# A change to a kernel

A Trainium2 kernel in raw Bass. Each change is traced through the code before it is run; then its result is given, and at the end why.

## The inputs

From the reference program:

~~~python
D_MODEL = 1024
BATCH = 1
SEQ = 256
DEPTH = 2
N_MIXERS = 2
D_PLE = 256
D_FF = 2816
RMS_EPS = 1e-6
SSD_EXPAND = 2
SSD_D_INNER = SSD_EXPAND * D_MODEL
SSD_HEAD_DIM = 64
SSD_HEADS = SSD_D_INNER // SSD_HEAD_DIM
SSD_GROUPS = 8
SSD_D_STATE = 128
SSD_CONV = 5
SSD_CHUNK = 128
SSD_BC = SSD_GROUPS * SSD_D_STATE
SSD_CONV_DIM = SSD_D_INNER + 4 * SSD_BC
SSD_IN_DIM = SSD_D_INNER + SSD_CONV_DIM + 2 * SSD_HEADS
GRID_W = 64
NA_HEAD_DIM = 64
NA_HEADS = D_MODEL // NA_HEAD_DIM
NA_WIN_ROWS = 8
NA_WIN_COLS = 16
NA_QBLOCK_COLS = 16
NA_KBLOCK_COLS = NA_QBLOCK_COLS + NA_WIN_COLS
NA_RPB_ROWS = 2 * NA_WIN_ROWS - 1
NA_RPB_COLS = 2 * NA_WIN_COLS - 1
N_SSD_LAYERS = (DEPTH + 1) // 2
N_NA_LAYERS = DEPTH // 2
DEPTH_2 = 1
HEAD_DIM = 64
N_HEADS_SB = 8
N_HEADS_FOX = 8
N_HEADS_MOBA = 8
BRANCH_WIDTH = 8 * HEAD_DIM
N_BRANCH = 3
D_FF_2 = 4 * D_MODEL
Q_BLOCK = 128
MOBA_BLOCK = 256
MOBA_TOPK = 3
MOBA_Q_CHUNK = 32
NEG_INF = -1e30
FORGET_BIAS_INIT = 2.0
def setup_inputs(seed=0):
    out = dict(first_inputs(seed))
    for name, value in second_inputs(seed + 1).items():
        if name != "x":
            out[name + "_2"] = value
    return out
def setup_inputs(seed=0):
    import zlib
    import numpy as np
    out = dict(_drawn_inputs(seed))
    spreads = {}
    factors = {'ffn1_norm': 4.668,
     'ffn2_norm': 7.13,
     'ple_norm': 27.648,
     'ple_post_norm': 21.557,
     'ssd_d': 7.285,
     'ssd_norm': 4.05,
     'na_q_norm': 24.889,
     'na_k_norm': 28.426,
     'na_rpb': 64.0,
     'norm_mix_2': 7.272,
     'norm_mlp_2': 17.704,
     'norm_final_2': 7.432,
     'b_forget_2': 2.8}
    for name, (base, spread) in spreads.items():
        noise = np.random.default_rng([zlib.crc32(name.encode()), seed]).standard_normal(out[name].shape)
        drawn = base * np.exp(spread * noise) if base else spread * noise
        out[name] = __import__('jax').numpy.asarray(drawn.astype(out[name].dtype))
    for name, factor in factors.items():
        out[name] = (out[name] * factor).astype(out[name].dtype)
    return out
~~~

## The kernel

This version passes the check below. Parts that the changes do not touch are left out, as marked.

~~~python
from contextlib import ExitStack
import numpy as np
import concourse.bass as bass
from concourse import mybir
F32 = mybir.dt.float32
F32R = mybir.dt.float32r
ALU = mybir.AluOpType
ACT = mybir.ActivationFunctionType
AX = mybir.AxisListType.X
P = 128
D = 1024
EPS = 1e-6
BIG = 1e30
NRAW, NSPL = 4, 3
TILE = 2048
C_ID, C_U, C_LO, C_SU, C_SL, C_NLO = (128 * i for i in range(6))
C_REL = 768
C_CM = C_REL + 384
C_NA = C_CM + 128
C_ONE = C_NA + 64
C_NEG = C_ONE + 1
C_HALF = C_NEG + 1
NCST = C_HALF + 2
NORMS = ["ffn1_norm", "mix_norm", "ffn2_norm", "ple_norm"]
PR_N = 0
PR_MIX2, PR_MLP2 = 64, 72
PR_SSD = 80
PR_CW = 96
PR_CB = PR_CW + 240
PR_QN = PR_CB + 48
PR_KN = PR_QN + 1
NPRM = PR_KN + 1
# ... lines 33 to 53 left out
class Queue:
    def __init__(self, name):
        self.name, self.items, self.count = name, [], 0
    def __call__(self, fn, *waits, inc=True):
        self.items.append((fn, [w for w in waits if w is not None], inc))
        if inc:
            self.count += 1
        return (self.name, self.count)
    def emit(self, eng, sems):
        met = {}
        for fn, waits, inc in self.items:
            for name, value in waits:
                if met.get(name, 0) < value:
                    eng.wait_ge(sems[name], value)
                    met[name] = value
            done = fn()
            if inc:
                done.then_inc(sems[self.name], 1)
def program(nc, dr, mem, banks, order):
    T, V, A, G = Queue("T"), Queue("V"), Queue("A"), Queue("G")
    S, AD = Queue("S"), A
    sems_used = {}
    found = []
    def mm(out, lhsT, rhs, *w, start, stop, inc=False, skip=False):
        return T(lambda: nc.tensor.matmul(out, lhsT, rhs, start=start, stop=stop, skip_group_check=skip), *w, inc=inc)
    def tr(out, in_, *w, inc=False):
        return T(lambda: nc.tensor.transpose(out, in_, ident), *w, inc=inc)
    def act(out, in_, func, *w, **kw):
        return A(lambda: nc.scalar.activation(out, in_, func, **kw), *w)
    def tt(q, out, a, b, op, *w):
        e = nc.vector if q is V else nc.gpsimd
        return q(lambda: e.tensor_tensor(out, a, b, op), *w)
    def ts(q, out, a, s1, s2, op0, op1, *w):
        e = nc.vector if q is V else nc.gpsimd
        if op1 is None:
            return q(lambda: e.tensor_scalar(out, a, s1, None, op0), *w)
        return q(lambda: e.tensor_scalar(out, a, s1, s2, op0, op1), *w)
    def stt(out, a, s, b, op0, op1, *w):
        return V(lambda: nc.vector.scalar_tensor_tensor(out, a, s, b, op0, op1), *w)
    def f(x):
        return x.bitcast(F32)
    def dma(q, name, out, in_, *w):
        e = nc.sync if q is S else nc.scalar if q is A else nc.gpsimd
        sems_used[name] = sems_used.get(name, 0) + 16
        q(lambda: e.dma_start(out, in_).then_inc(dr["sems"][name], 16), *w, inc=False)
        return (name, sems_used[name])
    cst, prm, hwb = mem["cst"], mem["prm"], mem["hwb"]
# ... lines 101 to 106 left out
    half = cst[:, C_HALF:C_HALF + 2]
    U, LO = cst[:, C_U:C_U + P], cst[:, C_LO:C_LO + P]
    SU, SL, NLO = cst[:, C_SU:C_SU + P], cst[:, C_SL:C_SL + P], cst[:, C_NLO:C_NLO + P]
    bf = [[] for _ in range(8)]
    class Rot:
        def __init__(self, *ids):
            self.ids, self.i = ids, 0
        def get(self):
            b = self.ids[self.i % len(self.ids)]
            self.i += 1
            return b
    xsrc = dr["x"].rearrange("a (t p) d -> p (a t) d", p=P)
    xin = [dma(S, ("d_x", "d_x1")[t], h[:, t, :], xsrc[:, t, :]) for t in range(2)]
    cin = dma(A, "d_c", cst[:, :], dr["cst"])
# ... lines 121 to 126 left out
    class Stream:
        def __init__(self):
            self.taken = self.split_n = self.dma_n = 0
            self.landed, self.hi_t, self.lo_t, self.rel = {}, {}, {}, {}
            self.pool_lo = False
        def load(self, n):
            if order is None or n >= len(order):
                return
            pieces, a, b = order[n]
            slot = mem["raw"][:, n % NRAW, 0:a * b].rearrange("p (a b) -> p a b", a=a)
            w = [self.hi_t[n - NRAW], self.lo_t[n - NRAW]] if n >= NRAW else []
            c = 0
            for src in pieces:
                wd = src.shape[2]
                tok = dma(S, f"d_w{n % NRAW}", slot[:, :, c:c + wd], src, *w)
                c += wd
            self.landed[n] = tok
        def split(self, n):
            pieces, a, b = order[n]
            raw = mem["raw"][:, n % NRAW, 0:a * b]
            hi, lo = mem["whi"][:, n % NSPL, 0:a * b], mem["wlo"][:, n % NSPL, 0:a * b]
            free = self.rel.get(n - NSPL)
            self.hi_t[n] = act(hi, raw, ACT.Identity, self.landed[n], free)
            self.lo_t[n] = tt(G if self.pool_lo else V, lo, raw, f(hi), ALU.subtract, self.hi_t[n], free)
            self.load(n + NRAW)
        def take(self, pieces, a, b, hold=False):
            n = self.taken
            self.taken += 1
            if order is None:
                found.append((pieces, a, b))
                n = 0
                v = lambda m: mem[m][:, 0, 0:a * b].rearrange("p (a b) -> p a b", a=a)
                return n, v("whi"), v("wlo"), []
            self.ahead(n + NSPL - hold)
            v = lambda m: mem[m][:, n % NSPL, 0:a * b].rearrange("p (a b) -> p a b", a=a)
            return n, v("whi"), v("wlo"), [self.hi_t[n], self.lo_t[n]]
        def ahead(self, n):
            while order is not None and self.split_n < min(n, len(order)):
                self.split(self.split_n)
                self.split_n += 1
        def done(self, n, tok):
            self.rel[n] = tok
    W = Stream()
    def wsrc(w, k0, nk, c0, nc_):
        return w[k0 * P:(k0 + nk) * P, c0:c0 + nc_].rearrange("(k p) c -> p k c", p=P)
    def featmajor(out, hi, lo, j, rhi, rlo, nk, *w):
        for k in range(nk):
            wk = list(w) if k == 0 else []
            mm(out, hi[:, k, j:j + P], rhi[:, k, :], *wk, start=k == 0, stop=False)
            mm(out, hi[:, k, j:j + P], rlo[:, k, :], start=False, stop=False)
            last = mm(out, lo[:, k, j:j + P], rhi[:, k, :], start=False, stop=k == nk - 1, inc=k == nk - 1)
        return last
    def featmajor_first(outs, hi, lo, rhi, rlo, nk, xw, *w):
# ... lines 180 to 186 left out
        toks = []
# ... lines 188 to 191 left out
        return toks
    def tokmajor(outs, hi, lo, xhi, xlo, k0, nk, first, final, *w, xw=None, ends=None):
        last = None
        if ends is not None:
            for t in range(2):
                a = 0
                for c, o in enumerate(outs[t]):
                    z = a + o.shape[1]
                    for k in range(nk):
                        xh, xl = xhi[:, k0 + k, t * P:(t + 1) * P], xlo[:, k0 + k, t * P:(t + 1) * P]
                        wk = list(w) if t + c + k == 0 else []
                        e = k == nk - 1
                        mm(o, xh, hi[:, k, a:z], *wk, xw[k][0] if xw else None, start=first and k == 0, stop=False)
                        mm(o, xh, lo[:, k, a:z], start=False, stop=False)
                        last = mm(o, xl, hi[:, k, a:z], xw[k][1] if xw else None, start=False, stop=final and e, inc=e)
                    ends[t].append(last)
                    a = z
            return last
        order_kt = [(k, t) for k in range(nk) for t in range(2)]
        for i, (k, t) in enumerate(order_kt):
            xh, xl = xhi[:, k0 + k, t * P:(t + 1) * P], xlo[:, k0 + k, t * P:(t + 1) * P]
            nco = len(outs[t])
            wid = [o.shape[1] for o in outs[t]]
            off = [sum(wid[:i]) for i in range(nco)]
            wk = list(w) if i == 0 else []
            wl = []
            if xw is not None:
                wk.append(xw[k][0])
                wl.append(xw[k][1])
            s0 = first and k == 0
            s1 = final and k == nk - 1
            for c in range(nco):
                mm(outs[t][c], xh, hi[:, k, off[c]:off[c] + wid[c]], *(wk if c == 0 else []), start=s0, stop=False)
            for c in range(nco):
                mm(outs[t][c], xh, lo[:, k, off[c]:off[c] + wid[c]], start=False, stop=False)
            for c in range(nco):
                e = k == nk - 1 and t == 1 and c == nco - 1
                last = mm(outs[t][c], xl, hi[:, k, off[c]:off[c] + wid[c]], *wl, start=False, stop=s1, inc=e)
        return last
    ss, ms, rs = st[:, 0:4], st[:, 4:6], st[:, 6:8]
    xn = mem["xn"]
    xnfree = [None]
    def rstd(h_tok):
        out = []
        for t in range(2):
            for c in range(2):
                k = slice(c * 512, (c + 1) * 512)
                a = act(xn[:, t, k], h[:, t, k], ACT.Square, h_tok[t][c], xnfree[0], scale=1.0 / 32, accum_out=ss[:, 2 * t + c:2 * t + c + 1])
            b = ts(V, ms[:, t:t + 1], ss[:, 2 * t:2 * t + 1], ss[:, 2 * t + 1:2 * t + 2], EPS, ALU.add, ALU.add, a)
            out.append(tt(G, rs[:, t:t + 1], ms[:, t:t + 1], half[:, t:t + 1], ALU.pow, b, cin))
        return out
    def parts(b, hi, lo, k0, gcol, *w):
        bank = banks[b]
        src = [bank[:, j * 256:j * 256 + 256] for j in range(2)]
        g = [prm[:, gcol + j:gcol + j + 1] for j in range(2)]
        for j in range(2):
            e1 = act(hi[:, k0 + j, :], src[j], ACT.Identity, *w, scale=g[j])
        toks = []
        for j in range(2):
            e2 = stt(lo[:, k0 + j, :], src[j], g[j], f(hi[:, k0 + j, :]), ALU.mult, ALU.subtract, e1)
            toks.append([e1, e2])
        bf[b] = [e2]
        return toks
    def norm_T(h_tok, gcol, hT_free, bs=(4, 5, 6, 7), ahead=0):
        r = rstd(h_tok)
        last = {}
        for t in range(2):
            x = [ts(V, xn[:, t, c * 512:(c + 1) * 512], h[:, t, c * 512:(c + 1) * 512], rs[:, t:t + 1], None, ALU.mult, None, r[t])
                 for c in range(2)]
            for i, b in enumerate(bs):
                for j in range(2):
                    k = 2 * i + j
                    last[b] = tr(banks[b][:, j * 256 + t * P:j * 256 + t * P + P], xn[:, t, k * P:(k + 1) * P],
                                 x[k // 4], cin, *(bf[b] if t + j == 0 else []), inc=t + j == 2)
        W.ahead(ahead)
        toks = []
        for i, b in enumerate(bs):
            toks += parts(b, hThi, hTlo, 2 * i, gcol + 2 * i, last[b], pin, hT_free)
        xnfree[0] = last[bs[3]]
        return toks
    ftmp, fa = mem["ftmp"], mem["fa"]
    acc = [[banks[4 + 2 * t + c] for c in range(2)] for t in range(2)]
    accb = [[4 + 2 * t + c for c in range(2)] for t in range(2)]
    hT_free = [None]
    aT_free = {}
    fa_free, ft_free = {}, {}
    nchunk = [0]
    def residual(ends, scalar, h_tok, base=4, *w):
        out = [[], []]
        for t in range(2):
            for c in range(2):
                o, k = banks[base + 2 * t + c], slice(c * 512, (c + 1) * 512)
                e = stt(h[:, t, k], o, scalar[t] if isinstance(scalar, list) else scalar, h[:, t, k], ALU.mult, ALU.add,
                        ends[t][c], h_tok[t][c], *w)
                bf[base + 2 * t + c] = [e]
                out[t].append(e)
        return out
    def ffn(h_tok, gcol, w_up, w_down, chunks, gated, after=None, ahead=0):
        xw = norm_T(h_tok, gcol, hT_free[0], (0, 1, 2, 3) if after else (4, 5, 6, 7), ahead)
        aft = after() if after else None
        rot = Rot(0, 1, 2, 3)
        act_tok = {}
        nf = w_down.shape[0]
        for c in range(chunks + 1):
            if c < chunks:
                slot = nchunk[0] % 3
                nchunk[0] += 1
                pe = {}
                bs = [rot.get(), rot.get()]
                for half_ in range(2):
                    col = half_ * nf + c * 256 if gated else (c * 2 + half_) * 256
                    n, hi, lo, w = W.take([wsrc(w_up, 0, 8, col, 256)], 8, 256)
                    outs = []
                    for j in range(2):
                        b, q = (bs[j], half_) if gated else (bs[half_], j)
                        outs.append((b, banks[b][:, q * 256:q * 256 + 256], bf[b] if q == 0 else []))
                    if c + half_ == 0:
                        pe[0, 0], pe[0, 1] = featmajor_first(outs, hi, lo, hThi, hTlo, 8, xw, *w)
                    else:
                        for j, (b, o, bw) in enumerate(outs):
                            pe[half_, j] = featmajor(o, hi, lo, j * P, hThi, hTlo, 8, *w, *bw)
                    W.done(n, pe[half_, 1])
                    hT_free[0] = pe[half_, 1]
                act_tok[c] = []
                if gated:
                    for j in range(2):
                        b, i = bs[j], j
                        e0 = act(ftmp[:, i, :], banks[b][:, 0:256], ACT.Silu, pe[1, j], ft_free.get(i))
                        e1 = tt(V, fa[:, i, 0:256], banks[b][:, 256:512], ftmp[:, i, :], ALU.mult, e0, pe[1, j], fa_free.get(i))
                        ft_free[i] = e1
# ... lines 322 to 338 left out
            if c >= 1:
                p = c - 1
                wid = 1 if gated else 2
                for q in range(wid):
# ... lines 343 to 349 left out
                    fw = sum((bf[b] for bb in accb for b in bb), []) if p == 0 and q == 0 else []
                    ends = [[], []] if fin_ else None
                    last = tokmajor(acc, hi, lo, xh, xl, 0, 2, p == 0 and q == 0, fin_, *w, *fw, xw=act_tok[p][2 * q:2 * q + 2], ends=ends)
                    W.done(n, last)
                aT_free[sl if gated else ("m", p % 2)] = aT_free["last"] = last
        return residual(ends, 0.5 if gated else 1.0, h_tok), aft
    def ple_first(i, free, row_free, base):
        pT, pThi, pTlo, pp, row = (mem[x] for x in (f"pT{i}", f"pThi{i}", f"pTlo{i}", "pp", "row"))
        ld = dma(S, "d_pt", pT[:, :, :], dr["pT"][i], *free)
        lr = dma(S, "d_row", row[:, :], dr["ple_post_norm"][i:i + 1, :].partition_broadcast(P), row_free)
        e1 = act(pThi[:, :, :], pT[:, :, :], ACT.Identity, ld, *free)
        e2 = tt(V, pTlo[:, :, :], pT[:, :, :], f(pThi[:, :, :]), ALU.subtract, e1, *free)
        n, hi, lo, w = W.take([wsrc(dr["ple_w_proj"][i], 0, 2, 0, D)], 2, D)
        outs = [[banks[base + 2 * t + c] for c in range(2)] for t in range(2)]
        fw = sum((bf[base + x] for x in range(4)), [])
        last = tokmajor(outs, hi, lo, pThi, pTlo, 0, 2, True, True, *w, *fw, e1, e2)
        W.done(n, last)
        def after():
            sp, mp, rp = st[:, 8:12], st[:, 12:14], st[:, 14:16]
            for t in range(2):
                for c in range(2):
                    o = pp[:, t, c * 512:(c + 1) * 512]
                    a = act(o, outs[t][c], ACT.Square, last, scale=1.0 / 32, accum_out=sp[:, 2 * t + c:2 * t + c + 1])
                    b = tt(V, o, outs[t][c], row[:, c * 512:(c + 1) * 512], ALU.mult, a, lr)
                    bf[base + 2 * t + c] = [b]
                m = ts(V, mp[:, t:t + 1], sp[:, 2 * t:2 * t + 1], sp[:, 2 * t + 1:2 * t + 2], EPS, ALU.add, ALU.add, a)
                r = tt(G, rp[:, t:t + 1], mp[:, t:t + 1], half[:, t:t + 1], ALU.pow, m)
            return b, r
        return after
    def ple_second(i, h_tok, first):
        pp, sg, rp = mem["pp"], mem["sg"], st[:, 14:16]
        xw = norm_T(h_tok, PR_N + 8 * (4 * i + 3), hT_free[0], (0, 1, 2, 3))
        outs = [[banks[4 + 2 * t + c] for c in range(2)] for t in range(2)]
        out = [[], []]
        for c in range(2):
            for k in range(2):
                n, hi, lo, w = W.take([wsrc(dr["ple_w_gate"][i], 4 * k, 4, c * 512, 512)], 4, 512, c + k == 2)
                fw = bf[4 + c] + bf[6 + c] if k == 0 else []
                ends = [[], []] if k else None
                last = tokmajor([[outs[t][c]] for t in range(2)], hi, lo, hThi, hTlo, 4 * k, 4, k == 0, k == 1, *w, *fw,
                                xw=xw[4 * k:4 * k + 4] if c == 0 else None, ends=ends)
                W.done(n, last)
                hT_free[0] = last
            for t in range(2):
                o = sg[:, t, c * 512:(c + 1) * 512]
                e0 = act(o, outs[t][c], ACT.Sigmoid, ends[t][0])
                bf[4 + 2 * t + c] = [e0]
                e1 = stt(o, o, rp[:, t:t + 1], pp[:, t, c * 512:(c + 1) * 512], ALU.mult, ALU.mult, e0, *first)
                e2 = tt(V, h[:, t, c * 512:(c + 1) * 512], h[:, t, c * 512:(c + 1) * 512], o, ALU.add, e1)
                out[t].append(e2)
        return out
    def ssd(h_tok):
        m = mem
        xs, gate, yThi, yTlo = m["xs"], m["gate"], m["yThi"], m["yTlo"]
        w_in, w_out = dr["ssd_w_in"][0], dr["ssd_w_out"][0]
        dtb, alog, dsk = rows[:, 0:64], rows[:, 64:128], rows[:, 128:160]
        dt, dta, cumk, dtmp = (m["dts"][:, i, :, :] for i in range(4))
        dkd, eoff, dtd, aexp = (m["dts2"][:, i, :] for i in range(4))
        xw = norm_T(h_tok, PR_N + 8 * 1, hT_free[0])
        rot = Rot(0, 1, 2, 3)
        gtok = {}
# ... lines 411 to 423 left out
        n, hi, lo, w = W.take([wsrc(w_in, 0, 8, 8192, 64)], 8, 64)
# ... lines 425 to 427 left out
        for t in range(2):
            e = tt(V, dta[:, t, :], banks[b2[t]][:, 0:64], dtb, ALU.add, last, rin)
            bf[b2[t]] = [e]
        e = act(dtmp, dta, ACT.Abs, e)
# ... lines 432 to 445 left out
        e1 = act(dkd, o[:, 128:192], ACT.Exp, ecum)
        e2 = act(eoff[:, 0:32], o[:, 32:64], ACT.Exp, pe)
# ... lines 448 to 480 left out
        def x_rows(g, es):
            b, sl = trot.get(), [(2 * g) % 4, (2 * g + 1) % 4]
            for j in range(2):
                for t in range(2):
                    pe = tr(banks[b][:, t * 256 + j * P:t * 256 + j * P + P], cv[:, sl[j], t * P:(t + 1) * P],
                            es[j], *(bf[b] if j + t == 0 else []), inc=j + t == 2)
            cv_free[sl[0]] = cv_free[sl[1]] = pe
            e = act(xs[:, g, :, :].rearrange("p t c -> p (t c)"), banks[b][:, :], ACT.Identity, pe)
            bf[b] = [e]
            xtok[g] = e
        late, convd = [], []
        def x_silu():
            if convd:
                g, sl, ev = convd.pop()
                late.append((g, [act(cv[:, sl[j], :], cv[:, sl[j], :], ACT.Silu, ev[j]) for j in range(2)]))
# ... lines 496 to 521 left out
            def after():
                ev = conv(b, [16 + 16 * d + g, 24 + 16 * d + g], [2 * d, 2 * d + 1], pe, True)
                for j in range(2):
                    i = 2 * d + j
                    e1 = act(th[:, i, :], cv[:, i, :], ACT.Tanh, ev[j], th_free.get(i))
                    e2 = stt(bc[:, g % 2, i, :], th[:, i, :], 1.0, cv[:, i, :], ALU.add, ALU.mult, e1, free.get(("bc", g % 2)))
                    cv_free[i] = th_free[i] = e2
                    bctok[g, d] = e2
            return after
        def scaled_x(g):
            hs = lambda x: x.rearrange("p t (h c) -> p t h c", h=4)
            for d in range(2):
                dv = dt[:, :, 32 * d + 4 * g:32 * d + 4 * g + 4].unsqueeze(3).to_broadcast([P, 2, 4, 64])
                tt(G, hs(xd[:, g % 2, d, :, :]), hs(xs[:, g, :, :]), dv, ALU.mult, xtok[g], edt, free.get(("xd", g % 2)))
                dv2 = dtd[:, 32 * d + 4 * g:32 * d + 4 * g + 4].unsqueeze(2).to_broadcast([P, 4, 64])
                e = tt(G, xdd[:, g % 2, d, :].rearrange("p (h c) -> p h c", h=4),
                       xs[:, g, d, :].rearrange("p (h c) -> p h c", h=4), dv2, ALU.mult, edtd, free.get(("xd", g % 2)))
                xdtok[g] = e
            dv = dsk[:, 4 * g:4 * g + 4].unsqueeze(1).unsqueeze(3).to_broadcast([P, 2, 4, 64])
            sktok[g] = tt(G, hs(yt[:, g % 2, :, :]), hs(xs[:, g, :, :]), dv, ALU.mult, rin, free.get(("yt", g % 2)), ygtok[g - 2][1] if g >= 2 else None)
# ... lines 542 to 556 left out
        def products(g):
            B = [bc[:, g % 2, 0, :], bc[:, g % 2, 2, :]]
            C = [bc[:, g % 2, 1, :], bc[:, g % 2, 3, :]]
# ... lines 560 to 604 left out
        def columns_of(g):
            b = rot3.get() if g < 7 else 5
            for j in range(2):
                for t in range(2):
                    pe = tr(banks[b][:, j * 256 + t * P:j * 256 + t * P + P], yt[:, g % 2, t, j * P:(j + 1) * P],
                            ygtok[g][0], *(bf[b] if j + t == 0 else []), inc=j + t == 2)
            free["yt", g % 2] = pe
            for t in range(2):
                e2 = act(sqj[:, g % 2, t, :], yt[:, g % 2, t, :], ACT.Square, ygtok[g][0], ygtok[g - 2][1] if g > 1 else None, accum_out=ssy[:, 2 * g + t:2 * g + t + 1])
            ygtok[g].append(e2)
            ytok[g] = parts(b, yThi, yTlo, 2 * g, PR_SSD + 2 * g, pe, xdtok[g], sktok[g])
# ... lines 616 to 648 left out
        e2 = ygtok[7][1]
# ... lines 650 to 654 left out
    def natt(h_tok, tb_tok):
        m = mem
        qn, v, qT, kT, tb, bm, sr, pt, sq = m["qn"], m["nv"], m["qT"], m["kT"], m["tb"], m["bm"], m["sr"], m["pt"], m["sq"]
# ... lines 658 to 723 left out
        def bias(hd):
            for t in range(2):
                base = tb[:, hd, :]
                ap = list(base.ap)
                win = bass.AP(base.tensor, base.offset + 249 - (3 - 2 * t) * 31, [list(ap[0]), [-31, 4], [-1, 64]])
                bmt[hd] = tt(G, bm[:, hd % 3, t, :].rearrange("p (r c) -> p r c", r=4), win, nam, ALU.add, *tb_tok, cin,
                             free.get(("bm", hd % 3)))
# ... lines 731 to 753 left out
        def stage2(hd):
            i, b = hd % 3, rot.get()
            for kt in range(2):
                for t in range(2):
                    pe = tr(banks[b][:, kt * 256 + t * P:kt * 256 + t * P + P], sr[:, i, t * 256 + kt * P:t * 256 + kt * P + P],
                            state[hd], *(bf[b] if kt + t == 0 else []), inc=kt + t == 2)
            free["sr", i] = pe
            e = act(pt[:, hd % 2, :], banks[b][:, :], ACT.Identity, pe, free.get(("pt", hd % 2)))
            bf[b] = [e]
            state[hd] = e
        def stage3(hd):
            p0 = 64 * (hd % 2)
            if hd % 2 == 0:
                state["o"] = rot.get()
            b = state["o"]
            for kt in range(2):
                pe = mm(banks[b][p0:p0 + 64, 0:256], v[:, kt, hd * 64:hd * 64 + 64], pt[:, hd % 2, kt * 256:kt * 256 + 256],
                        state[hd], vt, *(bf[b] if kt == 0 and hd % 2 == 0 else []), start=kt == 0, stop=kt == 1, inc=kt == 1)
            free["pt", hd % 2] = pe
            if hd % 2:
                k = hd // 2
                e1 = act(oThi[:, k, :], banks[b][:, 0:256], ACT.Identity, pe, hT_free[0])
                e2 = tt(V, oTlo[:, k, :], banks[b][:, 0:256], f(oThi[:, k, :]), ALU.subtract, e1)
                bf[b] = [e1, e2]
                otok[k] = [e1, e2]
# ... lines 779 to 781 left out
        for i in range(18):
            if i < 16:
                if i + 2 < 16:
                    bias(i + 2)
                stage1(i)
            if 1 <= i < 17:
                stage2(i - 1)
            if i >= 2:
                stage3(i - 2)
        out = [[], []]
        for c in range(2):
            bs = [2 * t + c for t in range(2)]
            for k in range(2):
                n, hi, lo, w = W.take([wsrc(w_out, 4 * k, 4, c * 512, 512)], 4, 512, c + k == 2)
                fw = bf[bs[0]] + bf[bs[1]] if k == 0 else []
                ends = [[], []] if k else None
                last = tokmajor([[banks[b]] for b in bs], hi, lo, oThi, oTlo, 4 * k, 4, k == 0, k == 1, *w, *fw,
                                xw=[otok[4 * k + x] for x in range(4)], ends=ends)
                W.done(n, last)
                hT_free[0] = last
            if c:
                first = ple_first(1, [free["q"], free["pt", 0], free["pt", 1]], None, 4)
            for t in range(2):
                e = tt(V, h[:, t, c * 512:(c + 1) * 512], banks[bs[t]], h[:, t, c * 512:(c + 1) * 512], ALU.add, ends[t][0], h_tok[t][c])
                bf[bs[t]] = [e]
                out[t].append(e)
        return out, first
    def three(h_tok):
        m = mem
        qk, v3, gts, s1, s2, ck = m["qk"], m["v3"], m["gts"], m["s1"], m["s2"], m["ckm"]
        lsg, cq, lt = m["lsg"], m["cq"], m["lt"]
        oT = m["oT"]
        w_in = dr["w_in_2"][0]
        xw = norm_T(h_tok, PR_MIX2, hT_free[0])
        rot = Rot(0, 1, 2, 3)
        qktok, vtok = {}, {}
        def qk_tile(col, which, half_):
# ... lines 819 to 826 left out
            W.done(n, pe)
            e = act(qk[:, which, 2 * half_:2 * half_ + 2, :].rearrange("p a b -> p (a b)"), banks[b][:, :], ACT.Identity, pe,
                    scale=0.125 if which % 2 == 0 else 1.0)
            bf[b] = [e]
            qktok[which, 2 * half_] = qktok[which, 2 * half_ + 1] = e
        def v_tiles(col, br):
            b2 = [rot.get(), rot.get()]
            for k in range(2):
                n, hi, lo, w = W.take([wsrc(w_in, 4 * k, 4, col, 512)], 4, 512)
                fw = bf[b2[0]] + bf[b2[1]] if k == 0 else []
                last = tokmajor([[banks[b][:, :]] for b in b2], hi, lo, hThi, hTlo, 4 * k, 4, k == 0, k == 1, *w, *fw)
                W.done(n, last)
            for t in range(2):
                e = act(v3[:, br, t, :], banks[b2[t]][:, :], ACT.Identity, last)
                bf[b2[t]] = [e]
            vtok[br] = e
# ... lines 843 to 848 left out
        n, hi, lo, w = W.take([wsrc(w_in, 0, 8, 3072, 8)], 8, 8)
# ... lines 850 to 868 left out
        def gate_tile(i):
            n, hi, lo, w = W.take([wsrc(w_in, 0, 8, 4616 + i * 256, 256)], 8, 256)
            b = grot.get()
            for j in range(2):
                pe = featmajor(banks[b][:, j * 256:j * 256 + 256], hi, lo, j * P, hThi, hTlo, 8, *w, *(bf[b] if j == 0 else []))
            W.done(n, pe)
            hT_free[0] = pe
            e = act(gts[:, 2 * i:2 * i + 2, :].rearrange("p a b -> p (a b)"), banks[b][:, :], ACT.Identity, pe)
            bf[b] = [e]
            gtok[i] = e
# ... lines 879 to 883 left out
        def two(x):
            ap = list(x.ap)
            return bass.AP(x.tensor, x.offset, [list(ap[0]), [256, 2], [1, P]])
        def qkap(which, hd, lo_, hi_):
            p0 = 64 * (hd % 2)
            return qk[p0:p0 + 64, which, hd // 2, lo_:hi_]
        def scores(br, hd, b):
            w = bf[b] + [qktok[2 * br, hd // 2], qktok[2 * br + 1, hd // 2]]
            q, k = 2 * br, 2 * br + 1
            if br == 0:
                mm(banks[b][:, 0:256], qkap(k, hd, 0, P), qkap(q, hd, 0, 256), *w, start=True, stop=True)
                return mm(banks[b][:, 256:384], qkap(k, hd, P, 256), qkap(q, hd, P, 256), start=False, stop=True, inc=True, skip=True)
            mm(banks[b][:, 0:P], qkap(q, hd, 0, P), qkap(k, hd, 0, P), *w, start=True, stop=True)
            return mm(banks[b][:, P:384], qkap(q, hd, P, 256), qkap(k, hd, 0, 256), start=True, stop=True, inc=True)
# ... lines 898 to 940 left out
        def stage2(n):
            br, i, j = n // 8, n % 3, n % 2
            s, o = s1[:, i, :], s2[:, j, :]
            b, e = state[n]
            if br == 0:
                mm(banks[b][:, 0:256], NLO, s[:, 0:256], e, start=False, stop=False, skip=True)
                mm(banks[b][:, P:256], neg.to_broadcast([P, P]), s[:, 256:384], start=False, stop=False, skip=True)
                pe = mm(banks[b][:, 256:384], NLO, s[:, 256:384], start=False, stop=True, inc=True, skip=True)
                free["s1", i] = pe
                e = ts(V, o, banks[b][:, 0:384], 0.0, None, ALU.min, None, pe, free.get(("s2", j)))
                bf[b] = [e]
                e = act(o, o, ACT.Exp, e)
                e = tt(V, two(o), two(o), SU.unsqueeze(1).to_broadcast([P, 2, P]), ALU.mult, e)
                state[n] = e
                return
            b = arot.get()
            tr(banks[b][:, 0:P], s[:, 0:P], e, *bf[b])
            tr(banks[b][:, P:256], s[:, P:256])
            pe = tr(banks[b][:, 256:384], s[:, 256:384], inc=True)
            free["s1", i] = pe
            e = act(o, banks[b][:, 0:384], ACT.Identity, pe, free.get(("s2", j)))
            bf[b] = [e]
            state[n] = e
        otok = {}
        def stage3(n):
            br, hd, j = n // 8, n % 8, n % 2
            p0 = 64 * (hd % 2)
            if hd % 2 == 0:
                state["o"] = arot.get()
            b = state["o"]
            mm(banks[b][p0:p0 + 64, 0:256], v3[:, br, 0, hd * 64:hd * 64 + 64], s2[:, j, 0:256], state[n], vtok[br],
               *(bf[b] if hd % 2 == 0 else []), start=True, stop=False, skip=True)
            pe = mm(banks[b][p0:p0 + 64, P:256], v3[:, br, 1, hd * 64:hd * 64 + 64], s2[:, j, 256:384], start=False, stop=True, inc=True, skip=True)
            free["s2", j] = pe
            if hd % 2:
                e = act(oT[:, br * 4 + hd // 2, :], banks[b][:, 0:256], ACT.Identity, pe)
                bf[b] = [e]
                otok[br] = e
# ... lines 979 to 994 left out
        for br in range(3):
# ... lines 996 to 999 left out
            lo4 = hTlo[:, sl:sl + 4, :].rearrange("p a b -> p (a b)")
            e1 = act(hi4, o4, ACT.Identity, otok[br], hT_free[0], rel.get(br - 2))
            e2 = tt(V, lo4, o4, f(hi4), ALU.subtract, e1)
            for c in range(2):
                n, hi, lo, w = W.take([wsrc(dr["w_branch_2"][0, br], 0, 4, c * 512, 512)], 4, 512)
                for q in range(4):
# ... lines 1006 to 1010 left out
                    if q % 2:
                        bk = slice(blk - 1, blk + 1)
                        fl = lambda x: x.rearrange("p a b -> p (a b)")
                        gsl = fl(gts[:, br * 8 + blk - 1:br * 8 + blk + 1, :])
# ... lines 1015 to 1019 left out
                        else:
                            e = tt(V, gsl, banks[b][:, :], gsl, ALU.mult, pe, *gw)
                            bf[b] = [e]
                            e = tt(V, fl(mix[:, bk, :]), fl(mix[:, bk, :]), gsl, ALU.add, e, mtok[blk])
                        mtok[blk - 1] = mtok[blk] = e
                        if br == 2:
                            a1 = act(fl(mixhi[:, bk, :]), fl(mix[:, bk, :]), ACT.Identity, e)
                            a2 = tt(V, fl(mixlo[:, bk, :]), fl(mix[:, bk, :]), f(fl(mixhi[:, bk, :])), ALU.subtract, a1)
                            mtok[blk - 1, "s"] = mtok[blk, "s"] = [a1, a2]
                W.done(n, pe)
            rel[br] = pe
        hT_free[0] = pe
        out = [[], []]
        for c in range(2):
            bs = [4 + 2 * t + c for t in range(2)]
            for k in range(2):
                n, hi, lo, w = W.take([wsrc(dr["w_out_2"][0], 4 * k, 4, c * 512, 512)], 4, 512, c + k == 2)
                fw = bf[bs[0]] + bf[bs[1]] if k == 0 else []
                ends = [[], []] if k else None
                last = tokmajor([[banks[b]] for b in bs], hi, lo, mixhi, mixlo, 4 * k, 4, k == 0, k == 1, *w, *fw,
                                xw=[mtok[4 * k + x, "s"] for x in range(4)], ends=ends)
                W.done(n, last)
            for t in range(2):
                e = tt(V, h[:, t, c * 512:(c + 1) * 512], banks[bs[t]], h[:, t, c * 512:(c + 1) * 512], ALU.add, ends[t][0], h_tok[t][c])
                bf[bs[t]] = [e]
                out[t].append(e)
        return out, last
    for n in range(NRAW):
        W.load(n)
    h_tok = [[x, x] for x in xin]
    tb_tok = []
    rp = dr["rpb"]
    for i in range(2):
        base = PR_N + 32 * i
        h_tok, _ = ffn(h_tok, base, dr["ffn1_w_gu"][i], dr["ffn1_w_down"][i], 11, True, ahead=1 - i)
        if i == 0:
            h_tok, first = ssd(h_tok)
        else:
            h_tok, first = natt(h_tok, tb_tok)
        h_tok, first = ffn(h_tok, base + 16, dr["ffn2_w_gu"][i], dr["ffn2_w_down"][i], 11, True, first)
        if i == 0:
            for half_ in range(2):
                src = bass.AP(rp.tensor, 464 - 249 - 15 - (4 - half_) * 31, [[1, 64], [465, 16], [1, 250]])
                tb_tok = [dma(S, "d_tb", mem["tb"][64 * half_:64 * half_ + 64, :, 0:250], src, aT_free["last"])]
        h_tok = ple_second(i, h_tok, first)
    h_tok, last = three(h_tok)
    lr = dma(A, "d_row", mem["row"][:, :], dr["norm_final_2"].rearrange("(a d) -> a d", a=1).partition_broadcast(P), last)
    h_tok, _ = ffn(h_tok, PR_MLP2, dr["w_up_2"][0], dr["w_down_2"][0], 8, False)
    r = rstd(h_tok)
    outd = dr["out"].rearrange("a (t p) d -> p (a t) d", p=P)
    for t in range(2):
        e = stt(xn[:, t, :], h[:, t, :], rs[:, t:t + 1], mem["row"][:, :], ALU.mult, ALU.mult, r[t], lr)
        fin = dma(S, "d_out", outd[:, t, :], xn[:, t, :], e)
    S(lambda: nc.sync.nop(), fin, inc=False)
    return dict(T=T, V=V, A=A, G=G, S=S), found
def layout(nc):
    at = [16512]
    mem = {}
    def put(name, shape, dt=F32, offset=None):
        size = int(np.prod(shape[1:])) * 4
        o = at[0] if offset is None else offset
        mem[name] = nc.alloc_sbuf_tensor_at(name, list(shape), dt, offset=o)
        if offset is None:
            at[0] += (size + 63) // 64 * 64
        return o + (size + 63) // 64 * 64
    put("cst", [P, NCST])
    put("prm", [P, NPRM])
    put("hwb", [P, 288])
    put("rows", [P, 168])
    put("row", [P, D])
    put("st", [P, 256])
    put("h", [P, 2, D])
    put("hThi", [P, 8, 256], F32R)
    put("hTlo", [P, 8, 256], F32R)
    a0 = at[0]
    put("aThi", [P, 3, 2, 256], F32R)
    put("aTlo", [P, 3, 2, 256], F32R)
    put("oT", [P, 12, 256], F32, a0)
    put("raw", [P, NRAW, TILE])
    put("whi", [P, NSPL, TILE], F32R)
    put("wlo", [P, NSPL, TILE], F32R)
    z = at[0]
    def phase(*items):
        o = z
        for name, shape, *dt in items:
            o = put(name, shape, dt[0] if dt else F32, o)
        if o > 229368:
            raise ValueError(f"{items[-1][0]} ends at {o}")
        return o
    phase(("ftmp", [P, 2, 256]), ("fa", [P, 2, 512]), ("pp", [P, 2, D]), ("xn", [P, 2, D]))
    for i, o in enumerate((z + 33 * 1024, z + 0)):
        put(f"pT{i}", [P, 2, 256], F32, o)
        put(f"pThi{i}", [P, 2, 256], F32R, o + 2048)
        put(f"pTlo{i}", [P, 2, 256], F32R, o + 4096)
    put("sg", [P, 2, D], F32, z + 48 * 1024 + 64)
    put("a4hi", [P, 2, 4, 256], F32R, z + 40960)
    put("a4lo", [P, 2, 4, 256], F32R, z + 40960 + 8192)
    end = phase(("xs", [P, 8, 2, 256]), ("gate", [P, 8, 2, 256]), ("bc", [P, 2, 4, 256]), ("xd", [P, 2, 2, 2, 256]), ("xdd", [P, 2, 2, 256]),
          ("E", [P, 4, 512]), ("Wt", [P, 2, 2, 512]), ("cv", [P, 4, 256]), ("th", [P, 4, 256]))
    o = a0
    for name, shape in (("cbm", [P, 4, P]), ("cbo", [P, 256]), ("yt", [P, 2, 2, 256]), ("yt2", [P, 2, 256]), ("dts", [P, 4, 2, 64]), ("dts2", [P, 4, 64])):
        o = put(name, shape, F32, o)
    put("dhi", [P, 2, 64], F32R, end)
    put("dlo", [P, 2, 64], F32R, end + 512)
    put("tri", [P, 2, P], F32R, end + 1024)
    put("yThi", [P, 16, 256], F32R, z)
    put("yTlo", [P, 16, 256], F32R, z + 16384)
    phase(("qn", [P, 4, 512]), ("nv", [P, 2, D]), ("qT", [P, 8, 256]), ("kT", [P, 8, 256]), ("tb", [P, 16, 256]), ("bm", [P, 3, 2, 256]),
          ("sr", [P, 3, 512]), ("pt", [P, 2, 512]), ("sq", [P, 2, 512]))
    phase(("qk", [P, 6, 4, 256]), ("v3", [P, 3, 2, 512]), ("gts", [P, 24, 256]), ("s1", [P, 3, 384]), ("s2", [P, 2, 384]), ("ckm", [P, 2, 384]),
          ("lsg", [P, 2, 8]), ("cq", [P, 2, 8]), ("lt", [P, 2, 8]))
    phase(("mixhi", [P, 8, 256], F32R), ("mixlo", [P, 8, 256], F32R), ("mix", [P, 8, 256]))
    return mem
def build(nc, dr):
    mem = layout(nc)
    with ExitStack() as ctx:
        banks = [ctx.enter_context(nc.psum_tensor(f"bank{i}", [P, 512], F32))[:, :] for i in range(8)]
        names = ["T", "V", "A", "G", "S", "d_x", "d_x1", "d_c", "d_p", "d_r", "d_pt", "d_row", "d_tb", "d_out"] + [f"d_w{i}" for i in range(NRAW)]
        sems = {n: ctx.enter_context(nc.semaphore("s_" + n)) for n in names}
        dr = dict(dr, sems=sems)
        _, order = program(nc, dr, mem, banks, None)
        q, _ = program(nc, dr, mem, banks, order)
        block = ctx.enter_context(nc.Block())
        @block.sync
        def _(e):
            q["S"].emit(e, sems)
        @block.scalar
        def _(e):
            q["A"].emit(e, sems)
        @block.vector
        def _(e):
            q["V"].emit(e, sems)
        @block.gpsimd
        def _(e):
            q["G"].emit(e, sems)
        @block.tensor
        def _(e):
            q["T"].emit(e, sems)
WHOLE = ["x", "ffn1_w_gu", "ffn1_w_down", "ffn2_w_gu", "ffn2_w_down", "ple_w_gate", "ple_w_proj", "ple_post_norm", "ssd_w_in",
         "ssd_dt_bias", "ssd_a_log", "ssd_d", "ssd_w_out", "na_w_qkv", "na_w_out", "w_in_2", "b_forget_2", "w_branch_2",
         "w_out_2", "w_up_2", "w_down_2", "norm_final_2"]
def columns(a):
    return np.asarray(a).reshape(-1, P).T
def kernel(**inputs):
# ... lines 1164 to 1167 left out
    prm = [columns(a[n][i]) for i in range(2) for n in NORMS]
# ... lines 1169 to 1178 left out
    for name, v in arrays.items():
        ins["in_" + name] = v
        dr[name] = nc.dram_tensor("in_" + name, v.shape, F32, kind="ExternalInput").ap()
    dr["out"] = nc.dram_tensor("out_0", (1, 256, D), F32, kind="ExternalOutput").ap()
# ... lines 1183 to 1186 left out
~~~

## The check

Each version is built for the chip and then run in the instruction-level simulator with its race detector on. The run must end, and the outputs must be finite and agree with the reference within bounds. A version can fail by a data race, a semaphore race, a deadlock, NaN or inf, wrong values, a read of memory that it has not written, or a refusal by the build. The simulator fills memory that was never written with NaN and refuses most reads of bytes that still belong to an earlier tile. The race detector takes semaphore waits and drains, with what follows from them, as order. Queue order serves between TensorE's matmuls and transposes, except in the row-tile case below; on another engine it does not order a compute instruction's write after an earlier compute instruction's read, whatever the distance. It also counts as data races, when nothing orders them, two engines on one PSUM bank and 32-partition quadrant, reads included; two matmuls from different row tiles of one tiling mode into one bank and quadrant; and two Pool instructions in which different Q7 cores both read or both write the same 16 partitions, the cores being counted from each operand's start partition. A wait on an engine's compute instruction covers its earlier compute instructions. Most reads of SBUF or PSUM bytes last written under another tensor's name are refused, padding included.

## Change 1, to the kernel above

~~~diff
--- before.py
+++ after.py
@@ -231,32 +231,40 @@
     ss, ms, rs = st[:, 0:4], st[:, 4:6], st[:, 6:8]
     xn = mem["xn"]
     xnfree = [None]
-    def rstd(h_tok):
-        out = []
-        for t in range(2):
-            for c in range(2):
-                k = slice(c * 512, (c + 1) * 512)
-                a = act(xn[:, t, k], h[:, t, k], ACT.Square, h_tok[t][c], xnfree[0], scale=1.0 / 32, accum_out=ss[:, 2 * t + c:2 * t + c + 1])
-            b = ts(V, ms[:, t:t + 1], ss[:, 2 * t:2 * t + 1], ss[:, 2 * t + 1:2 * t + 2], EPS, ALU.add, ALU.add, a)
-            out.append(tt(G, rs[:, t:t + 1], ms[:, t:t + 1], half[:, t:t + 1], ALU.pow, b, cin))
-        return out
+    class Residual:
+        def __init__(self):
+            self.tok, self.sq = [[None] * 2 for _ in range(2)], [None] * 2
+        def put(self, t, c, tok):
+            self.tok[t][c] = tok
+            k = slice(c * 512, (c + 1) * 512)
+            self.sq[t] = act(xn[:, t, k], h[:, t, k], ACT.Square, tok, xnfree[0], scale=1.0 / 32, accum_out=ss[:, 2 * t + c:2 * t + c + 1])
+            if t == 0 and c == 1:
+                self.rstd(0)
+        def rstd(self, t):
+            if t == 0 and self.sq[0] is None:
+                return self.r0
+            b = ts(V, ms[:, t:t + 1], ss[:, 2 * t:2 * t + 1], ss[:, 2 * t + 1:2 * t + 2], EPS, ALU.add, ALU.add, self.sq[t])
+            r = tt(G, rs[:, t:t + 1], ms[:, t:t + 1], half[:, t:t + 1], ALU.pow, b, cin)
+            if t == 0:
+                self.r0, self.sq[0] = r, None
+            return r
     def parts(b, hi, lo, k0, gcol, *w):
         bank = banks[b]
         src = [bank[:, j * 256:j * 256 + 256] for j in range(2)]
-        g = [prm[:, gcol + j:gcol + j + 1] for j in range(2)]
+        g, e1 = [prm[:, gcol + j:gcol + j + 1] for j in range(2)], []
         for j in range(2):
-            e1 = act(hi[:, k0 + j, :], src[j], ACT.Identity, *w, scale=g[j])
+            e1.append(act(hi[:, k0 + j, :], src[j], ACT.Identity, *w, scale=g[j]))
         toks = []
         for j in range(2):
-            e2 = stt(lo[:, k0 + j, :], src[j], g[j], f(hi[:, k0 + j, :]), ALU.mult, ALU.subtract, e1)
-            toks.append([e1, e2])
+            e2 = stt(lo[:, k0 + j, :], src[j], g[j], f(hi[:, k0 + j, :]), ALU.mult, ALU.subtract, e1[1])
+            toks.append([e1[j], e2])
         bf[b] = [e2]
         return toks
     def norm_T(h_tok, gcol, hT_free, bs=(4, 5, 6, 7), ahead=0):
-        r = rstd(h_tok)
         last = {}
         for t in range(2):
-            x = [ts(V, xn[:, t, c * 512:(c + 1) * 512], h[:, t, c * 512:(c + 1) * 512], rs[:, t:t + 1], None, ALU.mult, None, r[t])
+            r = h_tok.rstd(t)
+            x = [ts(V, xn[:, t, c * 512:(c + 1) * 512], h[:, t, c * 512:(c + 1) * 512], rs[:, t:t + 1], None, ALU.mult, None, r)
                  for c in range(2)]
             for i, b in enumerate(bs):
                 for j in range(2):
@@ -277,14 +285,14 @@
     fa_free, ft_free = {}, {}
     nchunk = [0]
     def residual(ends, scalar, h_tok, base=4, *w):
-        out = [[], []]
+        out = Residual()
         for t in range(2):
             for c in range(2):
                 o, k = banks[base + 2 * t + c], slice(c * 512, (c + 1) * 512)
                 e = stt(h[:, t, k], o, scalar[t] if isinstance(scalar, list) else scalar, h[:, t, k], ALU.mult, ALU.add,
-                        ends[t][c], h_tok[t][c], *w)
+                        ends[t][c], h_tok.tok[t][c], *w)
                 bf[base + 2 * t + c] = [e]
-                out[t].append(e)
+                out.put(t, c, e)
         return out
     def ffn(h_tok, gcol, w_up, w_down, chunks, gated, after=None, ahead=0):
         xw = norm_T(h_tok, gcol, hT_free[0], (0, 1, 2, 3) if after else (4, 5, 6, 7), ahead)
@@ -380,7 +388,7 @@
         pp, sg, rp = mem["pp"], mem["sg"], st[:, 14:16]
         xw = norm_T(h_tok, PR_N + 8 * (4 * i + 3), hT_free[0], (0, 1, 2, 3))
         outs = [[banks[4 + 2 * t + c] for c in range(2)] for t in range(2)]
-        out = [[], []]
+        out = Residual()
         for c in range(2):
             for k in range(2):
                 n, hi, lo, w = W.take([wsrc(dr["ple_w_gate"][i], 4 * k, 4, c * 512, 512)], 4, 512, c + k == 2)
@@ -396,7 +404,7 @@
                 bf[4 + 2 * t + c] = [e0]
                 e1 = stt(o, o, rp[:, t:t + 1], pp[:, t, c * 512:(c + 1) * 512], ALU.mult, ALU.mult, e0, *first)
                 e2 = tt(V, h[:, t, c * 512:(c + 1) * 512], h[:, t, c * 512:(c + 1) * 512], o, ALU.add, e1)
-                out[t].append(e2)
+                out.put(t, c, e2)
         return out
     def ssd(h_tok):
         m = mem
@@ -788,7 +796,7 @@
                 stage2(i - 1)
             if i >= 2:
                 stage3(i - 2)
-        out = [[], []]
+        out = Residual()
         for c in range(2):
             bs = [2 * t + c for t in range(2)]
             for k in range(2):
@@ -802,9 +810,9 @@
             if c:
                 first = ple_first(1, [free["q"], free["pt", 0], free["pt", 1]], None, 4)
             for t in range(2):
-                e = tt(V, h[:, t, c * 512:(c + 1) * 512], banks[bs[t]], h[:, t, c * 512:(c + 1) * 512], ALU.add, ends[t][0], h_tok[t][c])
+                e = tt(V, h[:, t, c * 512:(c + 1) * 512], banks[bs[t]], h[:, t, c * 512:(c + 1) * 512], ALU.add, ends[t][0], h_tok.tok[t][c])
                 bf[bs[t]] = [e]
-                out[t].append(e)
+                out.put(t, c, e)
         return out, first
     def three(h_tok):
         m = mem
@@ -1029,7 +1037,7 @@
                 W.done(n, pe)
             rel[br] = pe
         hT_free[0] = pe
-        out = [[], []]
+        out = Residual()
         for c in range(2):
             bs = [4 + 2 * t + c for t in range(2)]
             for k in range(2):
@@ -1040,13 +1048,16 @@
                                 xw=[mtok[4 * k + x, "s"] for x in range(4)], ends=ends)
                 W.done(n, last)
             for t in range(2):
-                e = tt(V, h[:, t, c * 512:(c + 1) * 512], banks[bs[t]], h[:, t, c * 512:(c + 1) * 512], ALU.add, ends[t][0], h_tok[t][c])
+                e = tt(V, h[:, t, c * 512:(c + 1) * 512], banks[bs[t]], h[:, t, c * 512:(c + 1) * 512], ALU.add, ends[t][0], h_tok.tok[t][c])
                 bf[bs[t]] = [e]
-                out[t].append(e)
+                out.put(t, c, e)
         return out, last
     for n in range(NRAW):
         W.load(n)
-    h_tok = [[x, x] for x in xin]
+    h_tok = Residual()
+    for t in range(2):
+        for c in range(2):
+            h_tok.put(t, c, xin[t])
     tb_tok = []
     rp = dr["rpb"]
     for i in range(2):
@@ -1065,7 +1076,7 @@
     h_tok, last = three(h_tok)
     lr = dma(A, "d_row", mem["row"][:, :], dr["norm_final_2"].rearrange("(a d) -> a d", a=1).partition_broadcast(P), last)
     h_tok, _ = ffn(h_tok, PR_MLP2, dr["w_up_2"][0], dr["w_down_2"][0], 8, False)
-    r = rstd(h_tok)
+    r = [h_tok.rstd(t) for t in range(2)]
     outd = dr["out"].rearrange("a (t p) d -> p (a t) d", p=P)
     for t in range(2):
         e = stt(xn[:, t, :], h[:, t, :], rs[:, t:t + 1], mem["row"][:, :], ALU.mult, ALU.mult, r[t], lr)
~~~

### Trace

1. The hunks, in order:
   - `rstd` becomes class `Residual`. Its `put` queues a Square on A into `xn[:, t, k]` and `ss`. At t=0, c=1 it also queues the V sum into `ms` and the G pow into `rs`.
   - `parts`: hi tokens are kept per j. Banks and buffers are unchanged.
   - `norm_T`: calls `h_tok.rstd(t)` inside the t loop.
   - `residual`, `ple_second`, `natt`, `three`: each h update is followed by `out.put(t, c, e)`.
   - Start: four puts on `xin`.
   - End: `rstd` for both t.

2. Python flow. `put(0,1)` calls `rstd(0)`, which stores `r0` and sets `sq[0]` to None. `norm_T` then gets `r0` from the early return. For t=1, `sq[1]` is the c=1 Square, and a wait on it covers the c=0 Square earlier on A. At the start the puts run (0,0), (0,1), (1,0), (1,1). In `natt` and `three` they run (0,0), (1,0), (0,1), (1,1), so `put(0,1)` still finds both Squares of t=0 queued. This closes. Uses of `h_tok` inside the partly omitted tail of `ssd` cannot be checked.

3. Statistics columns. Can an early pow overwrite `rs[:, 0:1]` while old readers are active? Outside the omitted lines of `ssd`, the old readers are the V scalings in `norm_T`, all earlier on V than `b`, and the pow waits for `b`. `ms` is rewritten on V after the V scalings that waited for the previous pow. A Square's `ss` rewrite waits for an h-update token on V that is later than the V read of `ss`. `half` is covered by `cin`. No fault there.

4. `parts`. For j=0 the matmul now waits for `e1[0]`, the writer of hi block k0, and for `e2` of j=0 before the lo block. Both stt instructions wait for `e1[1]`, which keeps A and V off the bank at the same time. `bf[b] = [e2]` is the last V read and follows `e1[1]`. This closes.

5. Square in `ffn`. `xn` was last read by the `norm_T` transposes, and `xnfree[0]` is the last of them. `ftmp`, `fa` and `pp` end at z+14336, where `xn` begins, so the new early write touches none of them. In `ple_second`, `sg` starts at z+49216. Both are clean.

6. Addresses of `xn`. The first phase has ftmp 2048 bytes, fa 4096 and pp 8192, so `xn` spans z+14336..z+22528. `xn[:, 0, 0:512]` is z+14336..z+16384. `xn[:, 1, 0:512]` is z+18432..z+20480. Any phase that aliases these bytes must be finished with them when a Square runs.

7. `natt`. Aliases are nv at z+8192..16384 and qT at z+16384..24576. Does the c=0 Square hit a live reader? It waits for e on V, which waits for `ends[t][0]`, a PE instruction after all printed stage3 matmuls that read `v`. The stage1 reads of qT also precede it in the program, though stage1's body is partly left out. The c=1 output matmuls read oThi/oTlo, whose definition is left out; the wait on `hT_free[0]` suggests they are not in this region, but that cannot be confirmed. `ple_first(1)` writes pT1, pThi1 and pTlo1 at z..z+6144, clear of `xn`. No visible fault.

8. `ssd`. yThi is z..z+16384 and yTlo z+16384..z+32768, both overlapping `xn`. The final projection and residual are left out, so whether Squares are ordered after every reader cannot be settled. Nothing is rested on it.

9. `three`. The last phase puts mixhi at z..8192, mixlo at z+8192..16384 and mix at z+16384..24576. Block 6 of mixlo starts at z+8192+6·1024 = z+14336. So `xn[:, 0, 0:512]` is exactly mixlo blocks 6 and 7. Which matmuls still read these after the first put?
   - c=0, k=1: `tokmajor(..., mixhi, mixlo, 4 * k, 4, ...)` with `ends` runs t=0 over blocks 4..7, increments into `ends[0]`, then t=1 over blocks 4..7. The t=1 pass reads `mixlo[:, 6, 128:256]` and `mixlo[:, 7, 128:256]` through `xl`.
   - c=1, k=1: both t read blocks 6 and 7 again.

10. The wait chain of the first Square. `out.put(0, 0, e)` queues `act(xn[:, 0, 0:512], h..., tok, xnfree[0])`. `tok` is V's add, which waits for `ends[0][0]`, the end of the t=0 pass only. `xnfree[0]` is the transpose from the `norm_T` at the head of `three`, long past. Does an earlier A instruction bring a later PE count? A's preceding work is weight splits, whose `free` is `rel[n - NSPL]`. The latest before the put is queued at the c=0, k=1 take: with n that take, it splits n+2 and waits for the matmuls of n-1. That is older than the c=0, t=1 pass. Nothing orders the Square after the t=1 pass or after c=1.

11. The reverse direction: do the PE reads come before or after by a wait on the Square? The c=0, t=1 matmuls wait for `xw` tokens of mix blocks and splits already queued, all below the Square's A count. The c=1, k=1 take uses a split queued two takes earlier, at c=0, k=1, also below it. The c=1, k=0 split is older still. `fw` for c=1 is banks 5 and 7's earlier releases. So the two sides are unordered.

12. What protected this before. `rstd` ran inside the final `ffn`, after `lr = dma(A, "d_row", ..., last)`. That DMA made the A queue wait for `last`, the last PE instruction of `three`, before any Square. The new Squares are queued ahead of it, so that wait no longer stands before them.

13. Consequence. The A write of z+14336..16384 races the PE reads of mixlo blocks 6 and 7. Where the write lands first, the c=1 matmuls would also read bytes last written as `xn`, and the sums would be wrong. The Square waits for just one V add, so that symptom is likely too. The missing order, however, exists on every schedule and already concerns the c=0, t=1 pass, earlier than the c=1 reads.

14. Deadlock check. The Square waits for V, V for PE c=0, and PE c=0 needs only splits queued before the Square. Splits queued after it wait for finished takes. No cycle.

15. Weighing. One certain fault is visible: the early Square in `three` over live mixlo blocks, with no wait in either direction. A foreign-tile read is a second symptom of the same overlap and depends on timing. The omitted `ssd` tail could hold a similar one earlier. The forecast is a data race.

Verdict before the run: it fails with a data race (chance of passing: 4 in 100).

### Result

The version failed with a data race.

~~~text
RaceCondition: Single-core race (core 0)
WRITE(xn_67) without proper synchronization with prior op READ(mixlo_116) which is PE instruction #10182, but this WRITE is only synchronized with PE instructions through #10173.
Prior Instruction I-17156 :  PE Matmult out=[dt.float32@bank6_set:[[512, 128], [1, 512]]] in=[dt.float32r@whi_62_set+1024:[[6144, 128], [1, 512]], dt.float32r@mixlo_116_set+1664:[[2048, 128], [1, 128]]] start_tensor_calc=False stop_tensor_calc=False tile_size=(128, 128) tile_position=(0, 0) 
Current Instruction I-2867 : ACT Activation wait:S[s_V]>=1248 out=[dt.float32@xn_67_set:[[2048, 128], [1, 512]], dt.float32@st_54_set:[[256, 128], [1, 1]]] in=[dt.float32@h_55_set:[[2048, 128], [1, 512]], 0, 0.03125, 0] func=ActivationFunctionType.Square  update:S[s_A]++1
  F
~~~

## Trying a fix

Steps 9 and 10 found it: `mixlo_116_set+1664` is block 6, token half 1 (6·256+128), read into bank6 by #10182; the Square waiting `S[s_V]>=1248` reaches only #10173. The Squares of `three` must follow its final `last`, which does not exist yet at the c=0 puts.

~~~diff
--- before.py
+++ after.py
@@ -1051,5 +1051,9 @@
                 e = tt(V, h[:, t, c * 512:(c + 1) * 512], banks[bs[t]], h[:, t, c * 512:(c + 1) * 512], ALU.add, ends[t][0], h_tok.tok[t][c])
                 bf[bs[t]] = [e]
-                out.put(t, c, e)
+                out.tok[t][c] = e
+        xnfree[0] = last
+        for t in range(2):
+            for c in range(2):
+                out.put(t, c, out.tok[t][c])
         return out, last
     for n in range(NRAW):
~~~

All four Squares of `three` now wait, through `xnfree[0]`, for the last PE read of mixhi and mixlo; the A and V reads of mix precede those matmuls. They are queued behind every split the matmuls need, so no cycle arises, and t=0 still gets its early pow. Statistics and `xnfree` uses stay ordered. The message came from the last mixer, which suggests that the left-out `ssd` tail is clean; that and the final `ffn` remain the risk. Chance of passing: 88 in 100.

The patched version passed the check.

The run confirms that the Squares of `three` are ordered; it ran on no chip. The patch cures the fault but adds more order than needed. "The Squares of `three` must follow its final `last`" holds because of shared bytes only for `out.put(0, 0, …)`: the other three write over `mix`, not `mixlo`. Of these, `out.put(1, 1, …)` follows `last` in any case, because its add waits for `ends[1][0]` at c=1, which is that same matmul. For `out.put(1, 0, …)` and `out.put(0, 1, …)` the patch gives up an overlap with the output matmuls that was safe; placing `xn` in `layout` over bytes that no phase still reads at that point could keep it, and free `out.put(0, 0, …)` too. The remark on the `ssd` tail was a guess.

## Why change 1 failed

The check's rule decides: one engine's write over bytes that another engine reads needs order, from waits or drains and what follows from them, that covers the last reader of its bytes. In the passing kernel, `rstd` ran after the A-queue DMA into `mem["row"]`, which waited for `last`. The Trainium skill's architecture overview also says that engines synchronise only through semaphores and calls unsynchronised access to the same memory a real hazard. The c=1 matmuls read blocks 6 and 7 again, so a chip would likely compute wrong values (not run).

The trace in hindsight. The forecast was right, by the real cause. Steps 9, 10 and 12 decided it and hold.

Step 8 left `ssd` open on omitted lines. The patched version keeps `xn` over `yThi` and `yTlo` and passed, so the check found no race there, though the printed lines do not show why. Step 7 rested partly on the unprinted place of `oThi` and `oTlo`; `natt` passed unchanged too. Step 13's foreign-tile read belongs to the same overlap; it was not reported.

To carry over. When a write to a scratch buffer is moved earlier, add up which buffers of the other phases share its bytes, and check that the new wait covers their last reader, not just the producer of the input. Look also for a wait, such as one on a DMA ahead in the same queue, that the move now bypasses.
